# A change to a kernel

A Trainium2 kernel in raw Bass. Each change is traced through the code before it is run; then its result is given, and at the end why.

## The inputs

From the reference program:

~~~python
D_MODEL = 1024
BATCH = 1
SEQ = 1024
DEPTH = 2
CTX_LEN = 256
GRID_W = 64
ROPE_BASE = 10000.0
Q_BLOCK = 128
RMS_EPS = 1e-6
LN_EPS = 1e-5
A_WIDTH = 512
A_KERNEL = 31
B_HEADS = 4
B_HEAD_DIM = 64
B_V_DIM = 2 * B_HEAD_DIM
B_QK_COLS = B_HEADS * 2 * B_HEAD_DIM
B_WIDTH = B_HEADS * B_V_DIM
AB_IN = 2 * A_WIDTH + 2 * B_QK_COLS + B_WIDTH
AB_OUT = A_WIDTH + B_WIDTH
C_HEADS = 16
C_NOPE = 64
C_ROPE = 32
C_V = 64
C_Q_RANK = 768
C_KV_RANK = 256
C_IN = C_Q_RANK + C_KV_RANK + C_ROPE
FFN_HIDDEN = 2816
FFN_KERNEL = 3
N_EVEN = (DEPTH + 1) // 2
N_ODD = DEPTH // 2
kernel_name = 'hybrid_conv_diffattn_mla_dit_trunk'
_drawn_inputs = setup_inputs
def setup_inputs(seed: int = 0) -> dict:
    key = jax.random.key(seed)
    ks = iter(jax.random.split(key, 40))
    def nrm(shape, scale):
        return jax.random.normal(next(ks), shape, jnp.float32) * scale
    def gain(shape):
        return 1.0 + nrm(shape, 0.05)
    D = D_MODEL
    F = FFN_HIDDEN
    return {
        'x': nrm((BATCH, SEQ, D), 1.0),
        'c': nrm((BATCH, D), 1.0),
        'ctx': nrm((BATCH, CTX_LEN, D), 1.0),
        'c_ctx': nrm((D,), 1.0),
        'ada_w': nrm((DEPTH, D, 6 * D), 0.5 * D ** -0.5),
        'ada_b': nrm((DEPTH, 6 * D), 0.02),
        'norm_mix_pre': gain((DEPTH, D)),
        'norm_mix_post': gain((DEPTH, D)),
        'norm_ffn_pre': gain((DEPTH, D)),
        'norm_ffn_post': gain((DEPTH, D)),
        'ffn_w_up': nrm((DEPTH, D, 2 * F), D ** -0.5),
        'ffn_conv_w': nrm((DEPTH, FFN_KERNEL, F), FFN_KERNEL ** -0.5),
        'ffn_conv_b': nrm((DEPTH, F), 0.02),
        'ffn_w_down': nrm((DEPTH, F, D), F ** -0.5),
        'ab_w_in': nrm((N_EVEN, D, AB_IN), D ** -0.5),
        'a_conv_w': nrm((N_EVEN, A_KERNEL, A_WIDTH), A_KERNEL ** -0.5),
        'a_conv_b': nrm((N_EVEN, A_WIDTH), 0.02),
        'a_ln_g': gain((N_EVEN, A_WIDTH)),
        'a_ln_b': nrm((N_EVEN, A_WIDTH), 0.02),
        'b_lambda': nrm((N_EVEN, 4, B_HEAD_DIM), 0.1),
        'b_subln': gain((N_EVEN, B_V_DIM)),
        'ab_w_out': nrm((N_EVEN, AB_OUT, D), AB_OUT ** -0.5),
        'c_w_in': nrm((N_ODD, D, C_IN), D ** -0.5),
        'c_q_norm': gain((N_ODD, C_Q_RANK)),
        'c_kv_norm': gain((N_ODD, C_KV_RANK)),
        'c_w_uq': nrm((N_ODD, C_Q_RANK, C_HEADS * (C_NOPE + C_ROPE)), C_Q_RANK ** -0.5),
        'c_w_ukv': nrm((N_ODD, C_KV_RANK, C_HEADS * (C_NOPE + C_V)), C_KV_RANK ** -0.5),
        'c_w_out': nrm((N_ODD, C_HEADS * C_V, D), (C_HEADS * C_V) ** -0.5),
    }
def setup_inputs(seed=0):
    import zlib
    import numpy as np
    out = dict(_drawn_inputs(seed))
    spreads = {}
    factors = {'norm_mix_pre': 3.671,
     'norm_ffn_post': 2.856,
     'ffn_conv_b': 7.992,
     'a_conv_b': 7.653,
     'a_ln_g': 5.226,
     'a_ln_b': 8.0,
     'b_lambda': 7.274,
     'b_subln': 3.791,
     'c_q_norm': 8.0,
     'c_kv_norm': 3.805}
    for name, (base, spread) in spreads.items():
        noise = np.random.default_rng([zlib.crc32(name.encode()), seed]).standard_normal(out[name].shape)
        drawn = base * np.exp(spread * noise) if base else spread * noise
        out[name] = jnp.asarray(drawn.astype(out[name].dtype))
    for name, factor in factors.items():
        out[name] = (out[name] * factor).astype(out[name].dtype)
    return out
~~~

## The kernel

This version passes the check below. Parts that the changes do not touch are left out, as marked.

~~~python
import math
from collections import namedtuple
from contextlib import ExitStack, contextmanager
import numpy as np
import concourse.bass as bass
from concourse import mybir
F32 = mybir.dt.float32
F32R = mybir.dt.float32r
ALU = mybir.AluOpType
ACT = mybir.ActivationFunctionType
AX = mybir.AxisListType
P = 128
BANK = 512
BLOCK = 32
D = 1024
KD = D // P
SEQ = 1024
CTX = 256
T = SEQ + CTX
XT = SEQ // P
TT = T // P
GRID_W = 64
ROPE_BASE = 10000.0
RMS_EPS = 1e-6
LN_EPS = 1e-5
A_WIDTH = 512
A_KERNEL = 31
B_HEADS = 4
# ... lines 29 to 39 left out
MIX_SHIFT, MIX_SCALE, MIX_GATE, FFN_SHIFT, FFN_SCALE, FFN_GATE = range(6)
# ... lines 41 to 43 left out
    def __init__(self, sem, ahead=0, step=1):
        self.sem, self.ahead, self.step = sem, ahead, step
# ... lines 46 to 48 left out
def stage(nc, name, signals, ahead=(), inherited=()):
# ... lines 50 to 59 left out
def exact_product(pe, out, a_hi, a_lo, b_hi, b_lo, first, last):
    pe.matmul(out, a_hi, b_hi, start=first, stop=False)
    pe.matmul(out, a_hi, b_lo, start=False, stop=False)
    return pe.matmul(out, a_lo, b_hi, start=False, stop=last)
def row(ap_1d, n=P):
    return ap_1d.rearrange("(a n) -> a n", a=1).broadcast_to([n, ap_1d.shape[0]])
def column(ap_1d):
    return ap_1d.rearrange("(k p) -> p k", p=P)
class Modulation:
    SIGNALS = ["ada0_in", "ada1_in", "ada2_in", "bias0_in", "bias1_in", "bias_clear", "ada_read", "row_done",
               "row0_stored", "row1_stored"]
    TILES = 4
    def __init__(self, nc, ctx, name, s, silu, mod, ada_w, ada_b, first, groups, width, ks, ring, ps):
        def sb(label, shape):
            return ctx.enter_context(nc.sbuf_tensor(f"{name}_{label}", shape, F32))
# ... lines 75 to 79 left out
        self.bias = sb("ada_b", [P, 2, width])
        self.rows = sb("mod_rows", [P, 2, width])
        self.ps = ps
# ... lines 83 to 90 left out
        g, part = divmod(n, self.pieces)
# ... lines 92 to 94 left out
        src = self.ada_w[layer].rearrange("(k p) n -> p k n", p=P)
# ... lines 96 to 108 left out
        g, part = divmod(n, self.pieces)
# ... lines 110 to 139 left out
        ps = ctx.enter_context(nc.psum_tensor("mod_ps", [P, BANK], F32))
        s = ctx.enter_context(stage(nc, "mod", Modulation.SIGNALS + ["cond_in", "silu_clear", "silu_done"]))
        m = Modulation(nc, ctx, "mod", s, silu, mod, ada_w, ada_b, 0, groups, BANK, 2, 3, lambda g: ps[:, :])
        block = ctx.enter_context(nc.Block())
# ... lines 144 to 154 left out
        def _(act):
            act.wait_ge(s.cond_in.sem, 32)
            act.wait_ge(s.silu_clear.sem, 1)
            act.activation(silu[:, :, 0:2], cond[:, :, :].rearrange("p r k -> p k r"), ACT.Silu)\
               .then_inc(s.silu_done.sem, 1)
        @block.tensor
        def _(pe):
            pe.wait_ge(s.silu_done.sem, 1)
            for n in range(LOADS):
                m.product(pe, n)
        @block.vector
        def _(dve):
            m.clear(dve)
            dve.memset(silu[:, :, :], 0.0).then_inc(s.silu_clear.sem, 1)
            for g in range(groups):
                m.add(dve, g)
# ... lines 171 to 173 left out
        block = ctx.enter_context(nc.Block())
        @block.sync
        def _(sp):
            for j, m in enumerate((ident, turn_a, turn_c)):
                sp.dma_start(m[:, :], consts[:, j * P:(j + 1) * P]).then_inc(s.const_in.sem, 16)
            sp.wait_ge(s.const_in.sem, 48)
class TokenTail:
    SIGNALS = ["half_set", "rows_in", "gs_done", "x0_in", "x1_in", "x2_in", "square", "rstd_step", "rstd", "post_step", "x_new",
               "x0_stored", "x1_stored", "x2_stored", "pre_step", "h_done", "h_turned", "h_hi", "h_lo"]
    def __init__(self, nc, ctx, name, s, post, pre, kinds, turns, ident):
        def sb(label, shape, dt=F32):
            return ctx.enter_context(nc.sbuf_tensor(f"{name}_{label}", shape, dt))
        self.s, self.post, self.pre, self.kinds, self.ident = s, post, pre, kinds, ident
        self.turns = turns
        self.x_in = [s.x0_in, s.x1_in, s.x2_in]
        self.x_stored = [s.x0_stored, s.x1_stored, s.x2_stored]
        self.x = sb("x", [P, 3, D])
        self.junk = sb("junk", [P, D])
        self.small = sb("small", [P, 8, TT])
        self.minus_half = sb("minus_half", [P, 1])
# ... lines 194 to 205 left out
    def kind(self, tile):
        return 0 if tile < XT else 1
# ... lines 208 to 230 left out
    def store_x(self, sp, turn, dst):
        s = self.s
        sp.wait_ge(s.x_new.sem, turn + 1)
        sp.dma_start(dst, self.x[:, turn % 3, :]).then_inc(self.x_stored[turn % 3].sem, 16)
# ... lines 235 to 272 left out
    def split_vector(self, dve, turn, hi, lo):
        s = self.s
        for b in range(2):
            dve.wait_ge(s.h_hi.sem, 2 * turn + b + 1)
            dve.tensor_tensor(lo[:, 4 * b:4 * b + 4, :],
                              self.turned[:, b, :].rearrange("p (k n) -> p k n", n=P),
                              hi[:, 4 * b:4 * b + 4, :].bitcast(F32), ALU.subtract).then_inc(s.h_lo.sem, 1)
# ... lines 280 to 299 left out
    def split_scalar(self, act, turn, hi):
        s = self.s
        for b in range(2):
            act.wait_ge(s.h_turned.sem, 2 * turn + b + 1)
            act.activation(hi[:, 4 * b:4 * b + 4, :], self.turned[:, b, :].rearrange("p (k n) -> p k n", n=P),
                           ACT.Copy).then_inc(s.h_hi.sem, 1)
# ... lines 306 to 310 left out
        ss, ms, rstd = (self.small[:, at + j, turn:turn + 1] for j in range(3))
# ... lines 312 to 333 left out
        block = ctx.enter_context(nc.Block())
        @block.sync
        def _(sp):
            def load_x(t):
                if t < TT:
                    tail.load_x(sp, t, x[t * P:(t + 1) * P, :] if t < XT
                                else ctx_rows[(t - XT) * P:(t - XT + 1) * P, :])
            tail.load_rows(sp)
            for t in range(TT):
                load_x(t)
        @block.scalar
        def _(act):
            act.wait_ge(s.gs_done.sem, 2)
            for t in range(TT + 1):
                if t < TT:
                    tail.pre_scalar(act, t)
                if t >= 1:
                    tail.split_scalar(act, t - 1, h_hi[:, :, (t - 1) * P:t * P])
# ... lines 352 to 360 left out
        def _(pool):
            tail.prepare_gpsimd(pool)
            for t in range(TT):
                tail.pre_gpsimd(pool, t)
        @block.tensor
        def _(pe):
            for t in range(TT):
                tail.turn_tensor(pe, t)
def project_conv_diff(nc, h_hi, h_lo, conv_out, qk, v_rows, w_in, conv_w, conv_b, cos, sin, turn):
    chunks = token_chunks(T)
# ... lines 371 to 374 left out
    AT = A_WIDTH // P
# ... lines 376 to 381 left out
        def sb(label, shape, dt=F32):
            return ctx.enter_context(nc.sbuf_tensor(f"ab_{label}", shape, dt))
        raw = sb("raw", [P, 2, KD, P])
        w_hi = sb("w_hi", [P, 2, KD, P], F32R)
        w_lo = sb("w_lo", [P, 2, KD, P], F32R)
# ... lines 387 to 395 left out
        part = sb("part", [P, SEQ])
# ... lines 397 to 407 left out
        block = ctx.enter_context(nc.Block())
# ... lines 409 to 416 left out
            def load(piece):
                if piece >= 2:
                    sp.wait_ge(s.w_ready.sem, piece - 1)
                a = columns(piece)
                sp.dma_start(raw[:, piece % 2, :, :], w_tiles[:, :, a:a + P]).then_inc(raw_in[piece % 2].sem, 16)
# ... lines 422 to 438 left out
            def weights(piece):
                if piece >= 2:
                    act.wait_ge(full[piece % 2].sem, NC * (piece // 2))
                hi(piece, w_hi[:, piece % 2, :, :])
# ... lines 443 to 503 left out
            def weights(piece):
                lo(piece, w_hi[:, piece % 2, :, :], w_lo[:, piece % 2, :, :])
# ... lines 506 to 542 left out
            def rest(i, j):
                dve.wait_ge(s.qk_hi_done.sem, 2 * i + j + 1)
                dve.tensor_tensor(qk_t[:, j, :].bitcast(F32R), qk_t[:, j, :], qk_hi[:, j, :].bitcast(F32), ALU.subtract)\
                   .then_inc(s.qk_lo_done.sem, 1)
# ... lines 547 to 676 left out
def ffn(nc, name, tokens, h_hi, h_lo, y_sum, w_up, conv_w, conv_b, w_down, residual=None):
    chunks = token_chunks(tokens)
    NC = len(chunks)
    TT = tokens // P
# ... lines 681 to 688 left out
        def sb(label, shape, dt=F32):
            return ctx.enter_context(nc.sbuf_tensor(f"{name}_{label}", shape, dt))
# ... lines 691 to 693 left out
        w_hi = sb("w_hi", [P, 4, D], F32R)
        w_lo = sb("w_lo", [P, 4, D], F32R)
# ... lines 696 to 713 left out
        block = ctx.enter_context(nc.Block())
# ... lines 715 to 818 left out
            def split(kind, tile, piece, back):
                dve.wait_ge(s.w_hi_done, piece + 1)
                dve.tensor_tensor(w_lo[:, kind, :], raw[:, kind, :], w_hi[:, kind, :].bitcast(F32),
                                  ALU.subtract).then_inc(s.w_ready, 1)
# ... lines 823 to 866 left out
            def _(pool):
                tail.prepare_gpsimd(pool)
                for t in range(TT):
                    tail.post_gpsimd(pool, t)
# ... lines 871 to 919 left out
def diff_attention(nc, o_heads, qk, v_rows, lam_vecs, ident, silu, mod, ada_w, ada_b, ada_first):
# ... lines 921 to 925 left out
    chunks = token_chunks(T)
# ... lines 927 to 954 left out
    with ExitStack() as ctx:
        def sb(label, shape, dt=F32):
            return ctx.enter_context(nc.sbuf_tensor(f"da_{label}", shape, dt))
# ... lines 958 to 979 left out
        block = ctx.enter_context(nc.Block())
        NEG_MAX, SUMS, INVERSE, FACTOR = 0, 2, 4, 6
# ... lines 982 to 1173 left out
class OutWeights:
    SIGNALS = ["w0_in", "w1_in", "w_hi_done", "w_ready"]
    def __init__(self, nc, ctx, name, w_out, raw=None):
        self.w_out = w_out
        self.hi = ctx.enter_context(nc.sbuf_tensor(f"{name}_w_hi", [P, KD, D], F32R))
        self.lo = ctx.enter_context(nc.sbuf_tensor(f"{name}_w_lo", [P, KD, D], F32R))
        self.raw = raw if raw is not None else ctx.enter_context(nc.sbuf_tensor(f"{name}_raw", [P, 2, D], F32))
    def load(self, sp, s, k):
        if k >= 2:
            sp.wait_ge(s.w_ready.sem, k - 1)
        sp.dma_start(self.raw[:, k % 2, :], self.w_out[k * P:(k + 1) * P, :])\
          .then_inc((s.w0_in, s.w1_in)[k % 2].sem, 16)
    def split_scalar(self, act, s, k):
        act.wait_ge((s.w0_in, s.w1_in)[k % 2].sem, 16 * (k // 2 + 1))
        act.activation(self.hi[:, k, :], self.raw[:, k % 2, :], ACT.Copy).then_inc(s.w_hi_done.sem, 1)
    def split_vector(self, dve, s, k):
# ... lines 1190 to 1330 stand in the diff
        w_hi, w_lo = weights.hi, weights.lo
        y = weights.raw
        ps = ctx.enter_context(nc.psum_tensor(f"{name}_ps", [P, 2, D], F32))
        s = ctx.enter_context(stage(nc, name, TokenTail.SIGNALS + ["y_full", "y_copied", "w_hi_done", "w_ready"]))
        tail = TokenTail(nc, ctx, name, s, post, pre, 2 if tokens > SEQ else 1, N, ident)
        block = ctx.enter_context(nc.Block())
        @block.sync
        def _(sp):
            tail.load_rows(sp)
            for t in range(2):
# ... lines 1341 to 1347 left out
        def _(pe):
            for t in range(N + 2):
                if t < N:
                    if t >= 2:
                        pe.wait_ge(s.y_copied.sem, t - 1)
                    rows = slice(t * P, (t + 1) * P)
                    if t == 0 and split_here:
                        for k in range(KD):
                            pe.wait_ge(s.w_ready.sem, k + 1)
                            for half in range(2):
                                cols = slice(half * BANK, (half + 1) * BANK)
                                mm = exact_product(pe, ps[:, 0, cols], y_hi[:, k, rows], y_lo[:, k, rows],
                                                   w_hi[:, k, cols], w_lo[:, k, cols], k == 0, k == KD - 1)
                        mm.then_inc(s.y_full.sem, 1)
                        continue
                    for half in range(2):
                        cols = slice(half * BANK, (half + 1) * BANK)
# ... lines 1365 to 1367 left out
                    mm.then_inc(s.y_full.sem, 1)
# ... lines 1369 to 1371 left out
        def _(act):
            if split_here:
                for k in range(KD):
                    act.activation(w_hi[:, k, :], y[:, k, :], ACT.Copy).then_inc(s.w_hi_done.sem, 1)
            act.wait_ge(s.gs_done.sem, tail.kinds * 2)
            for t in range(N + 2):
                if t < N:
                    act.wait_ge(s.y_full.sem, t + 1)
                    if t >= 2:
                        act.wait_ge(s.x_new.sem, t - 1)
                    act.activation(y[:, t % 2, :], ps[:, t % 2, :], ACT.Copy).then_inc(s.y_copied.sem, 1)
                    act.wait_ge(s.y_copied.sem, t + 1)
# ... lines 1384 to 1389 left out
        def _(dve):
            if split_here:
                for k in range(KD):
                    dve.wait_ge(s.w_hi_done.sem, k + 1)
# ... lines 1394 to 1412 left out
def project_latents(nc, y_sum, post, pre, x_old, x_new, w_in, q_gain, kv_gain, cq, ckv, k_pe, ident):
    N = TT
    splits = ((0, BANK), (BANK, C_Q_RANK - BANK), (C_Q_RANK, C_IN - C_Q_RANK))
    LATENTS = C_Q_RANK + C_KV_RANK
# ... lines 1417 to 1419 left out
    with ExitStack() as ctx:
        def sb(label, shape, dt=F32):
            return ctx.enter_context(nc.sbuf_tensor(f"lat_{label}", shape, dt))
        w_hi = sb("w_hi", [P, KD, C_IN], F32R)
        w_lo = sb("w_lo", [P, KD, C_IN], F32R)
        h_hi = sb("h_hi", [P, 2, KD, P], F32R)
        h_lo = sb("h_lo", [P, 2, KD, P], F32R)
# ... lines 1427 to 1429 left out
        gains = sb("gains", [P, LATENTS])
        small = sb("latent_norms", [P, 6, N])
        ps = ctx.enter_context(nc.psum_tensor("lat_ps", [P, 3, BANK], F32))
# ... lines 1433 to 1439 left out
        block = ctx.enter_context(nc.Block())
# ... lines 1441 to 1443 left out
        shares = {0: range(0, 3), 1: range(3, 6), 2: range(6, KD)}
# ... lines 1445 to 1585 left out
    for dst, src in ((k[0], k_parts[0]), (q[0], q_parts[0]), (q[1], q_parts[1]), (k[1], k_parts[1])):
        sp.dma_start(dst[0:C_NOPE, :].bitcast(F32), src[h * C_NOPE:(h + 1) * C_NOPE, :]).then_inc(signal, 16)
    first = C_HEADS * C_NOPE + h * C_ROPE
    for dst, src in zip(q, q_parts):
        sp.dma_start(dst[C_NOPE:C_NOPE + C_ROPE, :].bitcast(F32), src[first:first + C_ROPE, :]).then_inc(signal, 16)
def load_positions(sp, k, k_parts, signal):
    for dst, src in zip(k, k_parts):
# ... lines 1593 to 1607 left out
    N = len(items)
# ... lines 1609 to 1615 left out
        def sb(label, shape, dt=F32):
            return ctx.enter_context(nc.sbuf_tensor(f"up_{label}", shape, dt))
        cq_hi, cq_lo = (sb(f"cq_{n}", [P, CK, SEQ], F32R) for n in ("hi", "lo"))
        ckv_hi, ckv_lo = (sb(f"ckv_{n}", [P, KK, T], F32R) for n in ("hi", "lo"))
        wkv_hi, wkv_lo = (sb(f"wkv_{n}", [P, KK, 2, C_HEADS * C_V], F32R) for n in ("hi", "lo"))
        wq_hi, wq_lo = (sb(f"wq_{n}", [P, WSLOTS, CK, P], F32R) for n in ("hi", "lo"))
# ... lines 1622 to 1627 left out
        out_hi, out_lo = (sb(f"out_{n}", [P, 2, T], F32R) for n in ("hi", "lo"))
# ... lines 1629 to 1634 left out
        x_in, w_in = (s.x0_in, s.x1_in), (s.w0_in, s.w1_in)
        hi_stored, lo_stored = (s.hi0_stored, s.hi1_stored), (s.lo0_stored, s.lo1_stored)
        block = ctx.enter_context(nc.Block())
# ... lines 1638 to 1654 left out
        def tile_of(kind, j):
            return 3 * j if kind == "pe" else j // 2 * 3 + 1 + j % 2
# ... lines 1657 to 1911 left out
def latent_attention(nc, y_hi, y_lo, q_parts, k_parts, v_rows, ident, w_raw, w_out, q_first, k_first, first_in):
# ... lines 1913 to 1917 left out
    chunks = token_chunks(T)
# ... lines 1919 to 1934 left out
    with ExitStack() as ctx:
        def sb(label, shape, dt=F32):
            return ctx.enter_context(nc.sbuf_tensor(f"mla_{label}", shape, dt))
        qs = q_first, [sb(f"q_{n}", [HD, SEQ], F32R) for n in ("hi", "lo")]
        ks = k_first, [sb(f"k_{n}", [HD, T], F32R) for n in ("hi", "lo")]
# ... lines 1940 to 1946 left out
        sums = sb("sums", [P, UNITS])
# ... lines 1948 to 1955 left out
        block = ctx.enter_context(nc.Block())
# ... lines 1957 to 2137 left out
        def _(pool):
            def spread(p):
# ... lines 2140 to 2142 left out
                pool.tensor_copy(inv_rows[:, p % 2, :].rearrange("p (a b) -> p a b", b=C_V),
                                 inv[:, 2 * p:2 * p + 2].rearrange("p (a b) -> p a b", b=1)
                                 .broadcast_to([P, 2, C_V])).then_inc(s.inv_spread.sem, 1)
            spread(0)
            for p in range(PAIRS):
# ... lines 2148 to 2154 left out
                hi, lo = (y[rows, h // 2, j * 2 * P:(j + 1) * 2 * P] for y in (y_hi, y_lo))
                src = o_t[rows, p % 2, :, :].rearrange("p t q -> p (t q)")
                pool.wait_ge(s.o_done.sem, p + 1)
                pool.tensor_copy(hi, src).then_inc(s.y_rounded.sem, 1)
                pool.wait_ge(s.y_rounded.sem, p + 1)
                pool.tensor_tensor(lo, src, hi.bitcast(F32), ALU.subtract).then_inc(s.y_done.sem, 1)
# ... lines 2161 to 2164 left out
def trunk(nc, i, consts, ropes, out):
# ... lines 2166 to 2168 left out
    conv_out = scratch("conv", A_WIDTH, T)
    qk = [scratch(f"qk_{part}", 4 * B_HEADS * B_DIM, T) for part in ("hi", "lo")]
    v_rows = scratch("v", T, A_WIDTH)
    def mods(layer, part, kinds=2):
        first = (layer * 6 + part) * D
        return [mod[r, first:first + D] for r in range(kinds)]
    x = i.x[0]
    ctx_rows = i.ctx[0]
    with ExitStack() as ctx:
        def sb(label, shape, dt=F32):
            return ctx.enter_context(nc.sbuf_tensor(label, shape, dt))
        ident, turn_a, turn_c = (sb(n, [P, P]) for n in ("ident", "turn_a", "turn_c"))
# ... lines 2181 to 2183 left out
        with ExitStack() as layer0:
            h_hi = layer0.enter_context(nc.sbuf_tensor("h_hi0", [P, KD, T], F32R))
            h_lo = layer0.enter_context(nc.sbuf_tensor("h_lo0", [P, KD, T], F32R))
            first_norm(nc, h_hi, h_lo, x, ctx_rows,
                       (mods(0, MIX_SCALE), mods(0, MIX_SHIFT), i.norm_mix_pre[0]), ident)
            project_conv_diff(nc, h_hi, h_lo, conv_out, qk, v_rows, i.ab_w_in[0], i.a_conv_w[0], i.a_conv_b[0],
                              ropes[0], ropes[1], turn_a)
        o_heads = scratch("o_heads", A_WIDTH, T)
        diff_attention(nc, o_heads, qk, v_rows, i.b_lambda[0], ident, silu, mod, i.ada_w, i.ada_b, 2 * D)
        def old_rows(t):
            return x[t * P:(t + 1) * P, :] if t < XT else ctx_rows[(t - XT) * P:(t - XT + 1) * P, :]
        x1, x2, x3 = (scratch(n, T, D) for n in ("x1", "x2", "x3"))
        def tile_of(rows):
            return lambda t: rows[t * P:(t + 1) * P, :]
# ... lines 2198 to 2209 stand in the diff
                layer0.close()
                cq, ckv, k_pe = scratch("cq", C_Q_RANK, SEQ), scratch("ckv", C_KV_RANK, T), scratch("k_pe", C_ROPE, T)
                project_latents(nc, y_sum, (mods(0, FFN_GATE), i.norm_ffn_post[0]),
                                (mods(1, MIX_SCALE), mods(1, MIX_SHIFT), i.norm_mix_pre[1]), tile_of(x1),
                                tile_of(x2), i.c_w_in[0], i.c_q_norm[0], i.c_kv_norm[0], cq, ckv, k_pe, ident)
        q_parts = [scratch(f"mla_q_{part}", C_HEADS * (C_NOPE + C_ROPE), SEQ) for part in ("hi", "lo")]
        k_parts = [scratch(f"mla_k_{part}", C_HEADS * C_NOPE + C_ROPE, T) for part in ("hi", "lo")]
        mla_v = scratch("mla_v", T, C_HEADS * C_V)
        with ExitStack() as layer1:
            first_head = ExitStack()
            q_first, k_first = ([first_head.enter_context(nc.sbuf_tensor(f"{name}_first_{part}", [C_NOPE + C_ROPE, n],
# ... lines 2221 to 2225 left out
            y_hi = layer1.enter_context(nc.sbuf_tensor("y_hi1", [P, KD, SEQ], F32R))
            y_lo = layer1.enter_context(nc.sbuf_tensor("y_lo1", [P, KD, SEQ], F32R))
            with ExitStack() as projection:
                w_raw = projection.enter_context(nc.sbuf_tensor("out1_raw", [P, KD, D], F32))
# ... lines 2230 to 2232 left out
                weights = OutWeights(nc, projection, "out1", i.c_w_out[0], w_raw)
# ... lines 2234 to 2236 left out
            with nc.sbuf_tensor("y_sum1", [P, XT, D], F32, side="right") as y_sum:
# ... lines 2238 to 2243 left out
        half = dims // 4
# ... lines 2245 to 2270 left out
~~~

## The check

Each version is built for the chip and then run in the instruction-level simulator with its race detector on. The run must end, and the outputs must be finite and agree with the reference within bounds. A version can fail by a data race, a semaphore race, a deadlock, NaN or inf, wrong values, a read of memory that it has not written, or a refusal by the build. The simulator fills memory that was never written with NaN and refuses most reads of bytes that still belong to an earlier tile.

## Change 1, to the kernel above

~~~diff
--- before.py
+++ after.py
@@ -1190,141 +1190,378 @@
         dve.wait_ge(s.w_hi_done.sem, k + 1)
         dve.tensor_tensor(self.lo[:, k, :], self.raw[:, k % 2, :], self.hi[:, k, :].bitcast(F32), ALU.subtract)\
            .then_inc(s.w_ready.sem, 1)
-def join_conv_diff(nc, y_hi, y_lo, conv_out, o_heads, ln_g, ln_b, subln, weights):
-    CHUNK = 256
-    chunks = [(a, CHUNK) for a in range(0, T, CHUNK)]
-    shares = [range(2 * c, min(2 * c + 2, KD)) for c in range(len(chunks))]
+def join_project(nc, y_hi, y_lo, conv_out, o_heads, ln_g, ln_b, subln, w_out, post, pre, x_old, x_new, ident):
     AT = A_WIDTH // P
+    N = TT
+    LEAD = 2
+    NORMS = B_HEADS + 1
+    X, H, F, JUNK = 2, 5, 6, 7
+    gate_rows, post_gain = post
+    scale_rows, shift_rows, pre_gain = pre
+    SS, MS, RSTD = 0, 1, 2
+    POST, PRE = 0, 3
+    def kind(t):
+        return 0 if t < XT else 1
     with ExitStack() as ctx:
         def sb(label, shape, dt=F32):
-            return ctx.enter_context(nc.sbuf_tensor(f"join_{label}", shape, dt))
-        u = sb("u", [P, 2, AT, CHUNK])
-        o = sb("o", [P, 2, B_HEADS, CHUNK])
-        u_sq = sb("u_sq", [P, 2, AT, CHUNK])
-        o_sq = sb("o_sq", [P, 2, B_HEADS, CHUNK])
-        std = sb("std", [P, 1 + B_HEADS, CHUNK])
+            return ctx.enter_context(nc.sbuf_tensor(f"out0_{label}", shape, dt))
+        work = sb("work", [P, 8, D])
+        w_hi, w_lo = (sb(f"w_{n}", [P, KD, D], F32R) for n in ("hi", "lo"))
+        uo = sb("uo", [P, 2, KD, P])
+        sq = sb("sq", [P, KD, P])
+        gates = sb("gates", [P, 2, D])
+        cols = sb("cols", [P, 2, 2, KD])
+        gain_col = sb("gain_col", [P, KD])
+        gains = sb("gains", [P, 2 * AT + 1])
+        ms = sb("ms", [P, N, NORMS])
+        rstd = sb("rstd", [P, N, NORMS])
+        small = sb("small", [P, 6, N])
         ones = sb("ones", [P, P])
-        eps = sb("eps", [P, 2])
-        gains = sb("gains", [P, 2 * AT + 1])
-        ps = ctx.enter_context(nc.psum_tensor("join_ps", [P, 2 + B_HEADS, BANK], F32))
-        s = ctx.enter_context(stage(nc, "join", [
-            "small_in", "set", "subln_scaled", "u0_in", "u1_in", "o0_in", "o1_in", "sum_full", "centred", "u_squared",
-            "o_squared", "var_full", "ms_full", "u_std", "o_std", "u_rstd", "o_rstd", "u_normed", "o_normed",
-            "silu_done", "y_hi", "y_lo"] + OutWeights.SIGNALS))
-        u_in, o_in = [s.u0_in, s.u1_in], [s.o0_in, s.o1_in]
+        minus_half = sb("minus_half", [P, NORMS])
+        ps = ctx.enter_context(nc.psum_tensor("out0_ps", [P, 2, D], F32))
+        turned_ps = ctx.enter_context(nc.psum_tensor("out0_turned", [P, 2, BANK], F32))
+        sums_ps = ctx.enter_context(nc.psum_tensor("out0_sums", [P, BANK], F32))
+        head_ps = ctx.enter_context(nc.psum_tensor("out0_heads", [P, BANK], F32))
+        mean_ps, stat_ps, line_ps = sums_ps[:, 0:P], sums_ps[:, P:P + NORMS], sums_ps[:, 2 * P:3 * P]
+        s = ctx.enter_context(stage(nc, "out0", [
+            "uo0_in", "uo1_in", "small_in", "w_in", "cols_in", "gates_in", "gain_in", "x0_in", "x1_in", "x2_in",
+            "x0_stored", "x1_stored", "x2_stored", "set", "half_set", "w_hi_done", "w_ready", "cols_done", "gates_done",
+            "mean_full", "centred", "squared", "stat_full", "ms_done", "rstd_done", "spread", "normed", "silu_done",
+            "y_hi_done", "y_ready", "y_full", "y_copied", "post_squared", "post_ms", "post_rstd", "post_step",
+            "x_done", "pre_squared", "pre_ms", "pre_rstd", "h_done", "h_turned", "f_done", "h_hi", "h_lo"]))
+        uo_in = [s.uo0_in, s.uo1_in]
+        x_in, x_stored = [s.x0_in, s.x1_in, s.x2_in], [s.x0_stored, s.x1_stored, s.x2_stored]
         block = ctx.enter_context(nc.Block())
+        def tokens(t):
+            return slice(t * P, (t + 1) * P)
+        def stat(at, part, t):
+            return small[:, at + part, t:t + 1]
         @block.sync
         def _(sp):
+            def inputs(t):
+                if t >= N:
+                    return
+                if t >= 2:
+                    sp.wait_ge(s.y_ready.sem, t - 1)
+                for src, a in ((conv_out, 0), (o_heads, AT)):
+                    sp.dma_start(uo[:, t % 2, a:a + AT, :], src.rearrange("(k p) n -> p k n", p=P)[:, :, tokens(t)])\
+                      .then_inc(uo_in[t % 2].sem, 16)
+            def load_x(t):
+                if t >= N:
+                    return
+                if t < 3:
+                    sp.wait_ge(s.w_ready.sem, X + t + 1)
+                else:
+                    sp.wait_ge(x_stored[t % 3].sem, 16 * (t // 3))
+                    sp.wait_ge(s.h_done.sem, t - 2)
+                sp.dma_start(work[:, X + t % 3, :], x_old(t)).then_inc(x_in[t % 3].sem, 16)
+            def store_x(t):
+                sp.wait_ge(s.x_done.sem, t + 1)
+                sp.dma_start(x_new(t), work[:, X + t % 3, :]).then_inc(x_stored[t % 3].sem, 16)
+            def weights(k):
+                sp.dma_start(work[:, k, :], w_out[k * P:(k + 1) * P, :]).then_inc(s.w_in.sem, 16)
+                sp.wait_ge(s.w_in.sem, 16 * (k - 2)) if k >= 3 else None
+            inputs(0)
             sp.dma_start(gains[:, 0:AT], column(ln_g), allow_slow_non_contiguous=True).then_inc(s.small_in.sem, 16)
-            sp.dma_start(gains[:, AT:2 * AT], column(ln_b), allow_slow_non_contiguous=True)\
-              .then_inc(s.small_in.sem, 16)
+            sp.dma_start(gains[:, AT:2 * AT], column(ln_b), allow_slow_non_contiguous=True).then_inc(s.small_in.sem, 16)
             sp.dma_start(gains[:, 2 * AT:], column(subln)).then_inc(s.small_in.sem, 16)
-            for c, (a, n) in enumerate(chunks):
-                if c >= 2:
-                    sp.wait_ge(s.y_lo.sem, 8 * (c - 1))
-                sp.dma_start(u[:, c % 2, :, 0:n], conv_out.rearrange("(k p) n -> p k n", p=P)[:, :, a:a + n])\
-                  .then_inc(u_in[c % 2].sem, 16)
-                sp.dma_start(o[:, c % 2, :, 0:n], o_heads.rearrange("(k p) n -> p k n", p=P)[:, :, a:a + n])\
-                  .then_inc(o_in[c % 2].sem, 16)
-                for k in shares[c]:
-                    weights.load(sp, s, k)
+            for k in range(2):
+                weights(k)
+            inputs(1)
+            for k in range(2, KD):
+                weights(k)
+            for r in range(2):
+                sp.dma_start(cols[:, r, 0, :], column(scale_rows[r]), allow_slow_non_contiguous=True)\
+                  .then_inc(s.cols_in.sem, 16)
+                sp.dma_start(cols[:, r, 1, :], column(shift_rows[r]), allow_slow_non_contiguous=True)\
+                  .then_inc(s.cols_in.sem, 16)
+            sp.dma_start(gain_col[:, :], column(pre_gain), allow_slow_non_contiguous=True).then_inc(s.cols_in.sem, 16)
+            inputs(2)
+            for r in range(2):
+                sp.dma_start(gates[:, r, :], row(gate_rows[r])).then_inc(s.gates_in.sem, 16)
+            for t in range(3):
+                load_x(t)
+            sp.wait_ge(s.w_ready.sem, KD)
+            sp.dma_start(work[:, JUNK, :], row(post_gain)).then_inc(s.gain_in.sem, 16)
+            for t in range(1, N + 1):
+                inputs(t + 2)
+                store_x(t - 1)
+                load_x(t + 2)
+            for j in range(3):
+                sp.wait_ge(x_stored[j].sem, 16 * len(range(j, N, 3)))
         @block.tensor
         def _(pe):
+            def mean(t):
+                if t >= N:
+                    return
+                pe.wait_ge(uo_in[t % 2].sem, 32 * (t // 2 + 1))
+                if t:
+                    pe.wait_ge(s.normed.sem, 2 * t)
+                for k in range(AT):
+                    mm = pe.matmul(mean_ps, ones[:, :], uo[:, t % 2, k, :], start=k == 0, stop=k == AT - 1)
+                mm.then_inc(s.mean_full.sem, 1)
+            def sums(t):
+                if t >= N:
+                    return
+                pe.wait_ge(s.squared.sem, 2 * t + 2)
+                for j in range(B_HEADS):
+                    pe.matmul(stat_ps[:, j:j + 1], sq[:, AT + j, :], ones[:, 0:1], start=True, stop=True)
+                for k in range(AT):
+                    mm = pe.matmul(stat_ps[:, B_HEADS:NORMS], sq[:, k, :], ones[:, 0:1], start=k == 0, stop=k == AT - 1)
+                mm.then_inc(s.stat_full.sem, 1)
+            def spread(t):
+                if t >= N:
+                    return
+                pe.wait_ge(s.rstd_done.sem, t + 1)
+                pe.transpose(line_ps, rstd[:, t, B_HEADS:NORMS].broadcast_to([P, P]), ident[:, :])
+                for j in range(B_HEADS):
+                    mm = pe.transpose(head_ps[:, j * P:(j + 1) * P], rstd[:, t, j:j + 1].broadcast_to([P, P]), ident[:, :])
+                mm.then_inc(s.spread.sem, 1)
+            def step(t, k, half):
+                cols_ = slice(half * BANK, (half + 1) * BANK)
+                return exact_product(pe, ps[:, t % 2, cols_], y_hi[:, k, tokens(t)], y_lo[:, k, tokens(t)],
+                                     w_hi[:, k, cols_], w_lo[:, k, cols_], k == 0, k == KD - 1)
+            def turn(t):
+                pe.wait_ge(s.h_done.sem, t + 1)
+                if t:
+                    pe.wait_ge(s.f_done.sem, t)
+                for k in range(KD):
+                    mm = pe.transpose(turned_ps[:, k // 4, k % 4 * P:(k % 4 + 1) * P], work[:, H, k * P:(k + 1) * P],
+                                      ident[:, :])
+                mm.then_inc(s.h_turned.sem, 1)
             pe.wait_ge(s.set.sem, 1)
-            for c, (a, n) in enumerate(chunks):
-                b = c % 2
-                pe.wait_ge(u_in[b].sem, 16 * (c // 2 + 1))
-                if c:
-                    pe.wait_ge(s.centred.sem, AT * c)
-                for k in range(AT):
-                    mm = pe.matmul(ps[:, 0, 0:n], ones[:, :], u[:, b, k, 0:n], start=k == 0, stop=k == AT - 1)
-                mm.then_inc(s.sum_full.sem, 1)
-                for k in range(B_HEADS):
-                    pe.wait_ge(s.o_squared.sem, B_HEADS * c + k + 1)
-                    if c:
-                        pe.wait_ge(s.o_std.sem, B_HEADS * (c - 1) + k + 1)
-                    pe.matmul(ps[:, 2 + k, 0:n], ones[:, :], o_sq[:, b, k, 0:n], start=True, stop=True)\
-                      .then_inc(s.ms_full.sem, 1)
-                if c:
-                    pe.wait_ge(s.u_std.sem, c)
-                for k in range(AT):
-                    pe.wait_ge(s.u_squared.sem, AT * c + k + 1)
-                    mm = pe.matmul(ps[:, 1, 0:n], ones[:, :], u_sq[:, b, k, 0:n], start=k == 0, stop=k == AT - 1)
-                mm.then_inc(s.var_full.sem, 1)
+            for t in range(LEAD):
+                mean(t)
+                sums(t)
+                spread(t)
+            for t in range(N + 2):
+                if t >= 2:
+                    turn(t - 2)
+                if t >= N:
+                    continue
+                pe.wait_ge(s.y_ready.sem, t + 1)
+                if t >= 2:
+                    pe.wait_ge(s.y_copied.sem, t - 1)
+                if t == 0:
+                    for k in range(KD):
+                        pe.wait_ge(s.w_ready.sem, k + 1)
+                        for half in range(2):
+                            mm = step(t, k, half)
+                        if k == 2:
+                            mean(LEAD)
+                        if k == 5:
+                            sums(LEAD)
+                    mm.then_inc(s.y_full.sem, 1)
+                    spread(LEAD)
+                    continue
+                for k in range(KD):
+                    step(t, k, 0)
+                    if k == 3:
+                        mean(t + LEAD)
+                for k in range(KD):
+                    mm = step(t, k, 1)
+                    if k == 2:
+                        sums(t + LEAD)
+                mm.then_inc(s.y_full.sem, 1)
+                spread(t + LEAD)
         @block.scalar
         def _(act):
+            def weights(k):
+                act.wait_ge(s.w_in.sem, 16 * (k + 1))
+                act.activation(w_hi[:, k, :], work[:, k, :], ACT.Copy).then_inc(s.w_hi_done.sem, 1)
+            def square_heads(t):
+                if t >= N:
+                    return
+                act.wait_ge(uo_in[t % 2].sem, 32 * (t // 2 + 1))
+                if t:
+                    act.wait_ge(s.stat_full.sem, t)
+                act.activation(sq[:, AT:KD, :], uo[:, t % 2, AT:KD, :], ACT.Square).then_inc(s.squared.sem, 1)
+            def square_line(t):
+                if t >= N:
+                    return
+                act.wait_ge(s.centred.sem, t + 1)
+                act.activation(sq[:, 0:AT, :], uo[:, t % 2, 0:AT, :], ACT.Square).then_inc(s.squared.sem, 1)
+            def finish(t):
+                if t >= N:
+                    return
+                act.wait_ge(s.normed.sem, 2 * t + 2)
+                for k in range(AT):
+                    act.activation(uo[:, t % 2, k, :], uo[:, t % 2, k, :], ACT.Silu, scale=gains[:, k:k + 1],
+                                   bias=gains[:, AT + k:AT + k + 1]).then_inc(s.silu_done.sem, 1)
+                act.wait_ge(s.silu_done.sem, AT * (t + 1))
+                act.activation(y_hi[:, :, tokens(t)], uo[:, t % 2, :, :], ACT.Copy).then_inc(s.y_hi_done.sem, 1)
+            def copy(t):
+                act.wait_ge(s.y_full.sem, t + 1)
+                if t >= 2:
+                    act.wait_ge(s.x_done.sem, t - 1)
+                act.activation(work[:, t % 2, :], ps[:, t % 2, :], ACT.Copy).then_inc(s.y_copied.sem, 1)
+                act.wait_ge(s.y_copied.sem, t + 1)
+                if t:
+                    act.wait_ge(s.pre_squared.sem, t - 1)
+                else:
+                    act.wait_ge(s.gates_done.sem, 2)
+                act.activation(work[:, JUNK, :], work[:, t % 2, :], ACT.Square, accum_out=stat(POST, SS, t))\
+                   .then_inc(s.post_squared.sem, 1)
+            def square_x(t):
+                act.wait_ge(s.x_done.sem, t + 1)
+                act.wait_ge(s.post_squared.sem, t + 1)
+                act.activation(work[:, JUNK, :], work[:, X + t % 3, :], ACT.Square, accum_out=stat(PRE, SS, t))\
+                   .then_inc(s.pre_squared.sem, 1)
+            def modulated(t):
+                act.wait_ge(s.h_turned.sem, t + 1)
+                if t:
+                    act.wait_ge(s.h_lo.sem, t)
+                else:
+                    act.wait_ge(s.cols_done.sem, 4)
+                for k in range(KD):
+                    ins = act.activation(work[:, F, k * P:(k + 1) * P], turned_ps[:, k // 4, k % 4 * P:(k % 4 + 1) * P],
+                                         ACT.Identity, scale=cols[:, kind(t), 0, k:k + 1],
+                                         bias=cols[:, kind(t), 1, k:k + 1])
+                ins.then_inc(s.f_done.sem, 1)
+                act.wait_ge(s.f_done.sem, t + 1)
+                act.activation(y_hi[:, :, tokens(t)], work[:, F, :].rearrange("p (k n) -> p k n", n=P), ACT.Copy)\
+                   .then_inc(s.h_hi.sem, 1)
             act.wait_ge(s.small_in.sem, 48)
-            act.wait_ge(s.set.sem, 3)
-            for c, (a, n) in enumerate(chunks):
-                b = c % 2
-                act.wait_ge(o_in[b].sem, 16 * (c // 2 + 1))
-                if c >= 2:
-                    act.wait_ge(s.y_lo.sem, 8 * (c - 1))
-                for k in range(B_HEADS):
-                    act.activation(o_sq[:, b, k, 0:n], o[:, b, k, 0:n], ACT.Square).then_inc(s.o_squared.sem, 1)
-                for k in range(AT):
-                    act.wait_ge(s.centred.sem, AT * c + k + 1)
-                    act.activation(u_sq[:, b, k, 0:n], u[:, b, k, 0:n], ACT.Square).then_inc(s.u_squared.sem, 1)
-                for k in range(B_HEADS):
-                    act.wait_ge(s.ms_full.sem, B_HEADS * c + k + 1)
-                    if c:
-                        act.wait_ge(s.o_normed.sem, B_HEADS * (c - 1) + k + 1)
-                    act.activation(std[:, 1 + k, 0:n], ps[:, 2 + k, 0:n], ACT.Sqrt, scale=1.0 / P,
-                                   bias=eps[:, 1:2]).then_inc(s.o_std.sem, 1)
-                act.wait_ge(s.var_full.sem, c + 1)
-                if c:
-                    act.wait_ge(s.u_normed.sem, AT * c)
-                act.activation(std[:, 0, 0:n], ps[:, 1, 0:n], ACT.Sqrt, scale=1.0 / A_WIDTH, bias=eps[:, 0:1])\
-                   .then_inc(s.u_std.sem, 1)
-                for k in range(B_HEADS):
-                    act.wait_ge(s.o_normed.sem, B_HEADS * c + k + 1)
-                    act.activation(y_hi[:, AT + k, a:a + n], o[:, b, k, 0:n], ACT.Copy).then_inc(s.y_hi.sem, 1)
-                for k in range(AT):
-                    act.wait_ge(s.u_normed.sem, AT * c + k + 1)
-                    act.activation(u_sq[:, b, k, 0:n], u[:, b, k, 0:n], ACT.Silu, scale=gains[:, k:k + 1],
-                                   bias=gains[:, AT + k:AT + k + 1]).then_inc(s.silu_done.sem, 1)
-                for k in range(AT):
-                    act.wait_ge(s.silu_done.sem, AT * c + k + 1)
-                    act.activation(y_hi[:, k, a:a + n], u_sq[:, b, k, 0:n], ACT.Copy).then_inc(s.y_hi.sem, 1)
-                for k in shares[c]:
-                    weights.split_scalar(act, s, k)
+            square_heads(0)
+            square_line(0)
+            weights(0)
+            weights(1)
+            finish(0)
+            square_heads(1)
+            weights(2)
+            square_line(1)
+            for k in range(3, KD):
+                weights(k)
+            for t in range(N + 3):
+                if 1 <= t < N + 1:
+                    copy(t - 1)
+                square_heads(t + LEAD)
+                finish(t + 1)
+                square_line(t + LEAD)
+                if 1 <= t < N + 1:
+                    square_x(t - 1)
+                if 2 <= t < N + 2:
+                    modulated(t - 2)
         @block.vector
         def _(dve):
+            def weights(k):
+                dve.wait_ge(s.w_hi_done.sem, k + 1)
+                dve.tensor_tensor(w_lo[:, k, :], work[:, k, :], w_hi[:, k, :].bitcast(F32), ALU.subtract)\
+                   .then_inc(s.w_ready.sem, 1)
+            def spread_over(ap):
+                return ap.rearrange("p (a n) -> p a n", a=1).broadcast_to([P, AT, P])
+            def centre(t):
+                if t >= N:
+                    return
+                dve.wait_ge(s.mean_full.sem, t + 1)
+                part = uo[:, t % 2, 0:AT, :]
+                dve.scalar_tensor_tensor(out=part, in0=spread_over(mean_ps), scalar=-1.0 / A_WIDTH, in1=part,
+                                         op0=ALU.mult, op1=ALU.add).then_inc(s.centred.sem, 1)
+            def mean_squares(t):
+                if t >= N:
+                    return
+                dve.wait_ge(s.stat_full.sem, t + 1)
+                dve.tensor_scalar(ms[:, t, 0:B_HEADS], stat_ps[:, 0:B_HEADS], 1.0 / P, RMS_EPS, ALU.mult, ALU.add)
+                dve.tensor_scalar(ms[:, t, B_HEADS:NORMS], stat_ps[:, B_HEADS:NORMS], 1.0 / A_WIDTH, LN_EPS,
+                                  ALU.mult, ALU.add).then_inc(s.ms_done.sem, 1)
+            def normalise(t):
+                if t >= N:
+                    return
+                dve.wait_ge(s.spread.sem, t + 1)
+                line, heads = uo[:, t % 2, 0:AT, :], uo[:, t % 2, AT:KD, :]
+                dve.tensor_tensor(line, line, spread_over(line_ps), ALU.mult).then_inc(s.normed.sem, 1)
+                dve.scalar_tensor_tensor(out=heads, in0=heads, scalar=gains[:, 2 * AT:],
+                                         in1=head_ps[:, :].rearrange("p (k n) -> p k n", n=P), op0=ALU.mult,
+                                         op1=ALU.mult).then_inc(s.normed.sem, 1)
+            def split(t):
+                if t >= N:
+                    return
+                dve.wait_ge(s.y_hi_done.sem, t + 1)
+                dve.tensor_tensor(y_lo[:, :, tokens(t)], uo[:, t % 2, :, :], y_hi[:, :, tokens(t)].bitcast(F32),
+                                  ALU.subtract).then_inc(s.y_ready.sem, 1)
+            def prepare():
+                dve.wait_ge(s.cols_in.sem, 80)
+                for r in range(2):
+                    c = cols[:, r, 0, :]
+                    dve.tensor_scalar(c, c, 1.0, None, ALU.add).then_inc(s.cols_done.sem, 1)
+                    dve.wait_ge(s.cols_done.sem, 2 * r + 1)
+                    dve.tensor_tensor(c, c, gain_col[:, :], ALU.mult).then_inc(s.cols_done.sem, 1)
+                dve.wait_ge(s.gates_in.sem, 32)
+                dve.wait_ge(s.gain_in.sem, 16)
+                for r in range(2):
+                    g = gates[:, r, :]
+                    dve.tensor_tensor(g, g, work[:, JUNK, :], ALU.mult).then_inc(s.gates_done.sem, 1)
+                dve.wait_ge(s.gates_done.sem, 2)
+            def residual(t):
+                y, x = work[:, t % 2, :], work[:, X + t % 3, :]
+                dve.wait_ge(s.post_rstd.sem, t + 1)
+                dve.scalar_tensor_tensor(out=y, in0=y, scalar=stat(POST, RSTD, t), in1=gates[:, kind(t), :],
+                                         op0=ALU.mult, op1=ALU.mult).then_inc(s.post_step.sem, 1)
+                dve.wait_ge(s.post_step.sem, t + 1)
+                dve.wait_ge(x_in[t % 3].sem, 16 * (t // 3 + 1))
+                dve.tensor_tensor(x, x, y, ALU.add).then_inc(s.x_done.sem, 1)
+            def norm(t):
+                dve.wait_ge(s.pre_rstd.sem, t + 1)
+                dve.wait_ge(s.h_turned.sem, t) if t else dve.wait_ge(s.w_ready.sem, H + 1)
+                dve.tensor_scalar(work[:, H, :], work[:, X + t % 3, :], stat(PRE, RSTD, t), None, ALU.mult)\
+                   .then_inc(s.h_done.sem, 1)
+            def rest(t):
+                dve.wait_ge(s.h_hi.sem, t + 1)
+                dve.tensor_tensor(y_lo[:, :, tokens(t)], work[:, F, :].rearrange("p (k n) -> p k n", n=P),
+                                  y_hi[:, :, tokens(t)].bitcast(F32), ALU.subtract).then_inc(s.h_lo.sem, 1)
             dve.memset(ones[:, :], 1.0).then_inc(s.set.sem, 1)
-            dve.memset(eps[:, 0:1], LN_EPS).then_inc(s.set.sem, 1)
-            dve.memset(eps[:, 1:2], RMS_EPS).then_inc(s.set.sem, 1)
             dve.wait_ge(s.small_in.sem, 48)
             dve.tensor_scalar(gains[:, 2 * AT:], gains[:, 2 * AT:], 1.0 - LAMBDA_INIT, None, ALU.mult)\
-               .then_inc(s.subln_scaled.sem, 1)
-            dve.wait_ge(s.subln_scaled.sem, 1)
-            for c, (a, n) in enumerate(chunks):
-                b = c % 2
-                dve.wait_ge(s.sum_full.sem, c + 1)
-                for k in range(AT):
-                    part = u[:, b, k, 0:n]
-                    dve.scalar_tensor_tensor(out=part, in0=ps[:, 0, 0:n], scalar=-1.0 / A_WIDTH, in1=part,
-                                             op0=ALU.mult, op1=ALU.add).then_inc(s.centred.sem, 1)
-                for k in range(B_HEADS):
-                    dve.wait_ge(s.o_std.sem, B_HEADS * c + k + 1)
-                    dve.reciprocal(std[:, 1 + k, 0:n], std[:, 1 + k, 0:n]).then_inc(s.o_rstd.sem, 1)
-                for k in range(B_HEADS):
-                    dve.wait_ge(s.o_rstd.sem, B_HEADS * c + k + 1)
-                    part = o[:, b, k, 0:n]
-                    dve.scalar_tensor_tensor(out=part, in0=part, scalar=gains[:, 2 * AT:], in1=std[:, 1 + k, 0:n],
-                                             op0=ALU.mult, op1=ALU.mult).then_inc(s.o_normed.sem, 1)
-                dve.wait_ge(s.u_std.sem, c + 1)
-                dve.reciprocal(std[:, 0, 0:n], std[:, 0, 0:n]).then_inc(s.u_rstd.sem, 1)
-                dve.wait_ge(s.u_rstd.sem, c + 1)
-                for k in range(AT):
-                    part = u[:, b, k, 0:n]
-                    dve.tensor_tensor(part, part, std[:, 0, 0:n], ALU.mult).then_inc(s.u_normed.sem, 1)
-                for m in range(8):
-                    dve.wait_ge(s.y_hi.sem, 8 * c + m + 1)
-                    k, src = (AT + m, o) if m < B_HEADS else (m - B_HEADS, u_sq)
-                    dve.tensor_tensor(y_lo[:, k, a:a + n], src[:, b, k % AT, 0:n],
-                                      y_hi[:, k, a:a + n].bitcast(F32), ALU.subtract).then_inc(s.y_lo.sem, 1)
-                for k in shares[c]:
-                    weights.split_vector(dve, s, k)
+               .then_inc(s.set.sem, 1)
+            dve.wait_ge(s.set.sem, 2)
+            centre(0)
+            mean_squares(0)
+            weights(0)
+            weights(1)
+            normalise(0)
+            split(0)
+            centre(1)
+            weights(2)
+            mean_squares(1)
+            for k in range(3, KD):
+                weights(k)
+            for t in range(N + 3):
+                normalise(t + 1)
+                centre(t + LEAD)
+                if 1 <= t < N + 1:
+                    residual(t - 1)
+                split(t + 1)
+                mean_squares(t + LEAD)
+                if t == 0:
+                    prepare()
+                if 1 <= t < N + 1:
+                    norm(t - 1)
+                if 2 <= t < N + 2:
+                    rest(t - 2)
+        @block.gpsimd
+        def _(pool):
+            pool.memset(minus_half[:, :], -0.5).then_inc(s.half_set.sem, 1)
+            pool.wait_ge(s.half_set.sem, 1)
+            def inverse_roots(t):
+                if t >= N:
+                    return
+                pool.wait_ge(s.ms_done.sem, t + 1)
+                pool.tensor_tensor(rstd[:, t, :], ms[:, t, :], minus_half[:, :], ALU.pow).then_inc(s.rstd_done.sem, 1)
+            def inverse_root(t, at, squared, ms_done, rstd_done):
+                pool.wait_ge(squared.sem, t + 1)
+                pool.tensor_scalar(stat(at, MS, t), stat(at, SS, t), 1.0 / D, RMS_EPS, ALU.mult, ALU.add)\
+                    .then_inc(ms_done.sem, 1)
+                pool.wait_ge(ms_done.sem, t + 1)
+                pool.tensor_tensor(stat(at, RSTD, t), stat(at, MS, t), minus_half[:, 0:1], ALU.pow)\
+                    .then_inc(rstd_done.sem, 1)
+            inverse_roots(0)
+            inverse_roots(1)
+            for t in range(N + 1):
+                if t:
+                    inverse_root(t - 1, POST, s.post_squared, s.post_ms, s.post_rstd)
+                if t:
+                    inverse_root(t - 1, PRE, s.pre_squared, s.pre_ms, s.pre_rstd)
+                inverse_roots(t + LEAD)
 def project_out(nc, name, y_hi, y_lo, tokens, weights, post, pre, x_old, x_new, ident, split_here=False):
     N = tokens // P
     with ExitStack() as ctx:
@@ -2198,12 +2435,9 @@
         with ExitStack() as layer0:
             y_hi = layer0.enter_context(nc.sbuf_tensor("y_hi0", [P, KD, T], F32R))
             y_lo = layer0.enter_context(nc.sbuf_tensor("y_lo0", [P, KD, T], F32R))
-            with ExitStack() as projection:
-                weights = OutWeights(nc, projection, "out0", i.ab_w_out[0])
-                join_conv_diff(nc, y_hi, y_lo, conv_out, o_heads, i.a_ln_g[0], i.a_ln_b[0], i.b_subln[0], weights)
-                project_out(nc, "out0", y_hi, y_lo, T, weights, (mods(0, MIX_GATE), i.norm_mix_post[0]),
-                            (mods(0, FFN_SCALE), mods(0, FFN_SHIFT), i.norm_ffn_pre[0]), old_rows, tile_of(x1),
-                            ident)
+            join_project(nc, y_hi, y_lo, conv_out, o_heads, i.a_ln_g[0], i.a_ln_b[0], i.b_subln[0], i.ab_w_out[0],
+                         (mods(0, MIX_GATE), i.norm_mix_post[0]),
+                         (mods(0, FFN_SCALE), mods(0, FFN_SHIFT), i.norm_ffn_pre[0]), old_rows, tile_of(x1), ident)
             with nc.sbuf_tensor("y_sum0", [P, TT, D], F32, side="right") as y_sum:
                 ffn(nc, "ffn0", T, y_hi, y_lo, y_sum, i.ffn_w_up[0], i.ffn_conv_w[0], i.ffn_conv_b[0],
                     i.ffn_w_down[0])
~~~

### Trace

1. Hunk by hunk.
- Hunk 1 replaces `join_conv_diff` with `join_project`. It adds an 8-slot `work` buffer (weights in 0-7, later y in 0-1, x in 2-4, H 5, F 6, JUNK 7), `w_hi`/`w_lo`, `uo`, `sq`, `gates`, `cols`, statistics, four PSUM tensors, new signals and five engine programs.
- Hunk 2 removes the calls to `OutWeights`, `join_conv_diff` and `project_out` for layer 0 and calls `join_project`.

2. Space. PSUM: `ps` takes 4 banks, `turned_ps` 2, `sums_ps` 1, `head_ps` 1, so 8 of 8. SBUF per partition: `work` 32768, weights 65536, `uo` 8192, `sq` 4096, `gates` 8192, the small tensors about 1368, y_hi/y_lo 81920, `ident`, `turn_a` and `turn_c` 1536: 203608 against about 212992. `silu` and the rest at lines 2181-2183 are left out; about 9 KiB remains for them.

3. Does `sums_ps`, one bank with three uses, collide? `mean(t)` waits `normed >= 2*t`, so `line_ps` and `head_ps` of t-1 have been read. `sums(t)` waits `squared >= 2*t + 2`; `square_line` waits `centred`, so the mean has been read. `spread(t)` waits `rstd_done`, which follows `ms_done`, so the statistics have been read. PE writes and DVE reads of the bank alternate. `start=True` clears bits only after the earlier group has finished. For the other banks, `ps[t%2]` is guarded by `y_copied`, `turned_ps` by `f_done`.

4. Operands. `stat_ps[:, j:j+1]` is sq.T @ ones: tokens on partitions, shape [128,1]. The transpose of `rstd[:, t, j:j+1].broadcast_to([P, P])` gives out[i,j] = rstd[j], which is the spread wanted. `centre` and `normalise` take one PSUM input each. GpSimd touches only SBUF (`ms`, `rstd`, `small`, `minus_half`). No operand breaks a rule here.

5. Prologue, run by hand. ACT: heads 0, line 0, weights 0 and 1, finish 0, heads 1, weight 2, line 1, weights 3-7. DVE: centre 0, mean_squares 0, weights 0 and 1, normalise 0, split 0, centre 1, weight 2, mean_squares 1, weights 3-7. PE: mean, sums, spread of 0, then of 1. `mean(1)` needs `normed` 2 from normalise 0, which needs `spread` 1 from PE; that precedes. `square_line(1)` needs `centred` 2, which needs `y_hi_done` 1 from finish 0; that precedes. No cycle.

6. Loop t=0. PE takes `mean(2)` at k=2: it needs `uo_in[0]` 64, from `inputs(2)` after `y_ready` 1, and `normed` 4 from DVE normalise 1. `sums(2)` needs `squared` 6, from ACT after finish 1. GpSimd then supplies `rstd_done` 3 for `spread(2)`. Trip t: PE `turn(t-2)` needs `h_done` t-1, from DVE trip t-1; DVE `centre(t+2)` needs PE's `mean`, which precedes its own later waits. DVE `residual(t-1)` needs ACT `copy(t-1)`, whose `y_full` t comes from PE trip t-1. Last trips t=10,11: the guards `t >= N` return and only turn, norm, modulated and rest remain. No deadlock found.

7. Reuse of `work`. `load_x(t)` for t<3 waits `w_ready` 3, 4, 5 for slots 2, 3, 4: right. JUNK's gain waits `w_ready` 8. `copy(0)` follows `y_full` 1, hence all weights; it waits `gates_done` 2 before overwriting JUNK. `norm(0)` waits `w_ready` 6 for H. Later x loads wait for both the store and `h_done`. F waits `h_lo`. These close.

8. `copy(t)` waits `pre_squared >= t - 1`; for t=1 that is 0, while `square_x(0)` may still write JUNK. Is that a write-write race? Before the Square, the code waits `s.y_copied.sem, t + 1`, set by an ACT instruction issued after `square_x(0)`. The Trainium skill's PSUM page calls the ScalarE queue strict FIFO and says engine-attached increments fire on completion. On that reading the earlier square is done; the point is weaker than an explicit count, but not a clear fault.

9. Input semaphores. `small_in` 48, `cols_in` 80 (five DMAs), `gates_in` 32 and `gain_in` 16 are each waited at the full total. `uo_in[t % 2]` gets two DMAs and a wait of 32 per turn; the next pair goes only after `y_ready`. `x_in` has one per slot. All of these are unambiguous.

10. `w_in` remains. `weights(k)` issues `sp.dma_start(work[:, k, :], ...).then_inc(s.w_in.sem, 16)`, all eight on one semaphore. The SP waits only afterwards, `16 * (k - 2)` for k >= 3. So the DMAs of k=0, 1, 2, 3 can all be in flight before the first SP wait. ACT meanwhile runs `act.wait_ge(s.w_in.sem, 16 * (k + 1))`: weight 0 wants 16. Does 16 mean that DMA 0 landed?

11. Each DMA adds its 16 in parts, as its engines finish, and the Trainium skill's DMA page states that two in flight on one semaphore can pass the wait before the first has fully landed, asking for one semaphore per in-flight slot. With DMA 0 at 10 of 16 and DMA 1 at 6, the value is 16; ACT's `w_hi[:, 0, :]` copy would read `work[:, 0, :]` partly unwritten. Being on one SP queue is no help: the same page says completion is not FIFO per issuing engine.

12. Does anything else order them? The SP wait at k=3 needs 16 and is met by any mixture of four DMAs; at k=7 it needs 80 with eight issued. Neither ties a count to a particular DMA. Only ACT's last wait, 128, is exact; the waits 16 to 112 can be met by different increments. The removed `OutWeights.load` used `w0_in`/`w1_in` by parity, with `w_ready` holding back the next load to a slot; that protection is gone.

13. Weighing. Dataflow, space, banks and liveness close. The one fault is the shared `w_in`: intermediate waits that the increments of several outstanding DMAs can satisfy, present on the first weight. A reader of unfinished bytes follows from the same cause, but the ambiguous wait is met first, so a semaphore race is the forecast. The remaining doubt is whether the checker treats DMAs of one queue as finishing in order.

Verdict before the run: it fails with a semaphore race (chance of passing: 22 in 100).

### Result

The version failed with a semaphore race.

~~~text
SemaphoreRace: SP (I-5557) waits for semaphore $103 out0_w_in >= 16, which can be met by SP (I-5550) (incremented it to 16) and also by SP (I-5555) (incremented it to 64): on hardware the wait may pass after either.
~~~

## Trying a fix

Steps 10 to 12 found it: the SP wait for 16 on `out0_w_in` (I-5557) follows four loads, so I-5550 reaching 16 and I-5555 reaching 64 both meet it. Four semaphores are needed, each reused only after its previous load has landed, for SP's and ACT's waits.

~~~diff
--- before.py
+++ after.py
@@ -1225,5 +1225,6 @@
         mean_ps, stat_ps, line_ps = sums_ps[:, 0:P], sums_ps[:, P:P + NORMS], sums_ps[:, 2 * P:3 * P]
         s = ctx.enter_context(stage(nc, "out0", [
-            "uo0_in", "uo1_in", "small_in", "w_in", "cols_in", "gates_in", "gain_in", "x0_in", "x1_in", "x2_in",
+            "uo0_in", "uo1_in", "small_in", "w0_in", "w1_in", "w2_in", "w3_in", "cols_in", "gates_in", "gain_in",
+            "x0_in", "x1_in", "x2_in",
             "x0_stored", "x1_stored", "x2_stored", "set", "half_set", "w_hi_done", "w_ready", "cols_done", "gates_done",
             "mean_full", "centred", "squared", "stat_full", "ms_done", "rstd_done", "spread", "normed", "silu_done",
@@ -1231,4 +1232,5 @@
             "x_done", "pre_squared", "pre_ms", "pre_rstd", "h_done", "h_turned", "f_done", "h_hi", "h_lo"]))
         uo_in = [s.uo0_in, s.uo1_in]
+        w_in = [s.w0_in, s.w1_in, s.w2_in, s.w3_in]
         x_in, x_stored = [s.x0_in, s.x1_in, s.x2_in], [s.x0_stored, s.x1_stored, s.x2_stored]
         block = ctx.enter_context(nc.Block())
@@ -1260,6 +1262,7 @@
                 sp.dma_start(x_new(t), work[:, X + t % 3, :]).then_inc(x_stored[t % 3].sem, 16)
             def weights(k):
-                sp.dma_start(work[:, k, :], w_out[k * P:(k + 1) * P, :]).then_inc(s.w_in.sem, 16)
-                sp.wait_ge(s.w_in.sem, 16 * (k - 2)) if k >= 3 else None
+                if k >= 4:
+                    sp.wait_ge(w_in[k % 4].sem, 16 * (k // 4))
+                sp.dma_start(work[:, k, :], w_out[k * P:(k + 1) * P, :]).then_inc(w_in[k % 4].sem, 16)
             inputs(0)
             sp.dma_start(gains[:, 0:AT], column(ln_g), allow_slow_non_contiguous=True).then_inc(s.small_in.sem, 16)
@@ -1368,5 +1371,5 @@
         def _(act):
             def weights(k):
-                act.wait_ge(s.w_in.sem, 16 * (k + 1))
+                act.wait_ge(w_in[k % 4].sem, 16 * (k // 4 + 1))
                 act.activation(w_hi[:, k, :], work[:, k, :], ACT.Copy).then_inc(s.w_hi_done.sem, 1)
             def square_heads(t):
~~~

Loads 4 to 7 each wait for the full 16 of the load four before, so their increments follow the ones that ACT's first wait counts; its second wait, for 32, counts everything. At most four weight loads stay in flight and no cycle is added. The stage grows from 45 signals to 48. The other input semaphores look exact. What remains is a fault hidden behind this one, such as ordering on `work[:, JUNK, :]` or values out of bounds. Chance of passing: 80 in 100.

The patched version passed the check.

The run confirms, for the check, that `w_in[k % 4]` removes the ambiguity; the patched version was not run on a chip. It is a cure: reuse of a semaphore follows a wait for its earlier load, and ACT's waits identify their loads. All eight early loads and the limit of four in flight stay. "Four semaphores are needed" holds for that limit with ACT waiting for each load by itself. SP now makes no throttle wait after the k=7 load. The code shows no other place to mend.

## Why change 1 failed

The message reports a wait that either of two increments can meet. The Trainium skill's DMA page gives the rule that avoids it: one semaphore per in-flight slot. Before the change, `OutWeights.load` alternated two semaphores and held load k until `w_ready` reached k - 1. A chip could be harmed too: SP's wait guards no data, but ACT's guards `work[:, k, :]`, and that page reports stale reads measured on trn2 in this pattern. This kernel was not run on a chip.

The trace in hindsight. The forecast was right. Steps 10 to 12 decided it, and step 12 found the SP wait at k=3 that the message names. Steps 10 and 11 led with ACT's wait, which is ambiguous as well but is not in the message.

Step 6 is false where it says of "Last trips t=10,11" that "only turn, norm, modulated and rest remain". At t=10 the test `1 <= t < N + 1` still holds with N=10, so `copy(9)`, `square_x(9)` and `residual(9)` run too. Step 12 calls `OutWeights.load` removed, but the class stays in the code; the change removes only layer 0's use of it.

The result settles step 13's doubt: the checker does not assume that DMAs of one queue finish in order. The patched version settles, for the check only, the doubts over step 2's left-out lines and step 8's JUNK order.

To carry over. When a change puts several loads in flight on one semaphore, compare each wait below the full total with every load on that semaphore that it does not count. Such a load is safe if its increments are ordered after the wait, or after the increments that the wait counts. Otherwise wait for the full total, or give each outstanding load its own semaphore.
